# A change to a kernel

A Trainium2 kernel in Tile. Each change is traced through the code before it is run; then its result is given, and at the end why.

## The inputs

From the reference program:

~~~python
D_MODEL = 1024
BATCH = 1
SEQ = 512
DEPTH = 1
PLE_DIM = 256
EPS = 1e-6
GLA_HEADS = 4
GLA_DK = D_MODEL // 2 // GLA_HEADS
GLA_DV = D_MODEL // GLA_HEADS
GLA_RANK = 16
GLA_TAU = 16.0
GLA_CHUNK = 64
GLA_QK_W = GLA_HEADS * GLA_DK
GLA_V_W = GLA_HEADS * GLA_DV
ATT_GROUPS = ((128, 1), (512, 4), (2048, 16))
ATT_HEADS_PER_GROUP = 4
ATT_HEAD_DIM = 128
N_ATT_GROUPS = len(ATT_GROUPS)
N_ATT_HEADS = N_ATT_GROUPS * ATT_HEADS_PER_GROUP
ATT_W = ATT_HEADS_PER_GROUP * ATT_HEAD_DIM
ATT_BLOCK = 128
REL_BUCKETS = 32
REL_MAX_DIST = 2048
D_FF = 4 * D_MODEL
NEG_INF = -1e30
SPLIT_SIZES = (GLA_QK_W, GLA_QK_W, GLA_V_W, GLA_V_W, GLA_RANK,
               N_ATT_GROUPS * 3 * ATT_W, 2 * D_MODEL)
IN_COLS = sum(SPLIT_SIZES)
kernel_name = "hybrid_gla_dilated_attn_gated_block"
_drawn_inputs = setup_inputs
def setup_inputs(seed: int = 0) -> dict:
    key = jax.random.key(seed)
    ks = jax.random.split(key, 20)
    def nrm(k, shape, scale):
        return jax.random.normal(k, shape, jnp.float32) * scale
    return {
        "x": nrm(ks[0], (BATCH, SEQ, D_MODEL), 1.0),
        "p": nrm(ks[1], (DEPTH, BATCH, SEQ, PLE_DIM), 1.0),
        "ln1": 1.0 + nrm(ks[2], (DEPTH, D_MODEL), 0.02),
        "w_in": nrm(ks[3], (DEPTH, D_MODEL, IN_COLS), D_MODEL ** -0.5),
        "w_a2": nrm(ks[4], (DEPTH, GLA_RANK, GLA_QK_W), GLA_RANK ** -0.5),
        "b_a": nrm(ks[5], (DEPTH, GLA_QK_W), 0.1),
        "gla_gn": 1.0 + nrm(ks[6], (DEPTH, GLA_V_W), 0.02),
        "w_o_gla": nrm(ks[7], (DEPTH, GLA_V_W, D_MODEL), GLA_V_W ** -0.5),
        "w_o_attn": nrm(ks[8], (DEPTH, ATT_W, D_MODEL), ATT_W ** -0.5),
        "w_out": nrm(ks[9], (DEPTH, D_MODEL, D_MODEL), D_MODEL ** -0.5),
        "ln2": 1.0 + nrm(ks[10], (DEPTH, D_MODEL), 0.02),
        "w_mlp1": nrm(ks[11], (DEPTH, D_MODEL, D_FF), D_MODEL ** -0.5),
        "w_mlp2": nrm(ks[12], (DEPTH, D_FF, D_MODEL), D_FF ** -0.5),
        "ln3": 1.0 + nrm(ks[13], (DEPTH, D_MODEL), 0.02),
        "w_pp": nrm(ks[14], (DEPTH, PLE_DIM, D_MODEL), PLE_DIM ** -0.5),
        "w_pg": nrm(ks[15], (DEPTH, D_MODEL, D_MODEL), D_MODEL ** -0.5),
        "rel_bias": nrm(ks[16], (REL_BUCKETS, N_ATT_HEADS), 0.5),
        "ln_f": 1.0 + nrm(ks[17], (D_MODEL,), 0.02),
    }
def setup_inputs(seed=0):
    import zlib
    import numpy as np
    out = dict(_drawn_inputs(seed))
    spreads = {}
    factors = {'ln1': 4.029,
     'b_a': 3.896,
     'gla_gn': 8.0,
     'ln2': 12.282,
     'ln3': 200.0,
     'ln_f': 23.689,
     'rel_bias': 2.988,
     'p': 8.0,
     'w_pp': 8.0,
     'w_pg': 8.0}
    for name, (base, spread) in spreads.items():
        noise = np.random.default_rng([zlib.crc32(name.encode()), seed]).standard_normal(out[name].shape)
        drawn = base * np.exp(spread * noise) if base else spread * noise
        out[name] = __import__('jax').numpy.asarray(drawn.astype(out[name].dtype))
    for name, factor in factors.items():
        out[name] = (out[name] * factor).astype(out[name].dtype)
    return out
~~~

## The kernel

This version passes the check below. Parts that the changes do not touch are left out, as marked.

~~~python
import math
from contextlib import ExitStack
import numpy as np
import concourse.bass as bass
import concourse.tile as tile
from concourse import mybir
from concourse._compat import with_exitstack
F32 = mybir.dt.float32
F32R = mybir.dt.float32r
I32 = mybir.dt.int32
AF = mybir.ActivationFunctionType
OP = mybir.AluOpType
AX = mybir.AxisListType
PSUM = bass.MemoryType.PSUM
DRAM = bass.MemoryType.DRAM
P = 128
T = 512
D = 1024
KC = D // P
EPS = 1e-6
NEG = -1e30
HD_SCALE = 128 ** -0.5
NS = 4
GQ, GK, GV, GR, GHA, ATT, GATE = 0, 512, 1024, 2048, 3072, 3088, 7696
def att_col(g, which):
    return ATT + (g * 3 + which) * 512
QUADS = ("quad", "quadh", "quadt", "quadw", "quadk")
TIGHTS = ("og",)
CHAINED = ("r", "gb", "ga", "og", "wo")
MLP2 = (("A11", 0), ("S1", 0), ("A11", 1), ("A11", 2), ("S2", 0), ("S1", 1), ("A11", 3), ("S4", 0), ("S2", 1), ("S1", 2),
        ("A12", 0), ("S4", 1), ("S2", 2), ("S1", 3), ("A12", 1), ("S4", 2), ("S2", 3), ("A12", 2), ("S3", 0), ("S4", 3),
        ("S3", 1), ("S3", 2), ("S3", 3), ("A12", 3), ("A22", 0), ("A22", 1), ("A22", 2), ("A22", 3))
XOF = {"A11": "B11", "S1": "T1", "S2": "T2", "S4": "B22", "A12": "B21", "S3": "T3", "A22": "T4"}
SEVEN = (0, 1, 2, 3)
STORED = tuple(("S1", c) for c in SEVEN) + (("S3", 0), ("S3", 1))
def weight_units():
    u = []
    def fm(name, src, col, n, row=0):
        for j in range(n):
            u.append((f"{name}.{j}", "fm", src, row, col + j * P))
    def quad(name, src, col, kind="quad", chunk=0):
        for m, k in ((0, 0), (1, 0), (1, 1), (0, 1)):
            u.append((f"{name}.A{m + 1}{k + 1}", kind, src, 2 * chunk + k, col + m * (256 if kind == "quadt" else P)))
    def quadk(name, src, cs):
        for m, k in ((0, 0), (1, 0), (1, 1), (0, 1)):
            for i in range(2):
                u.append((f"{name}.A{m + 1}{k + 1}.{i}", "quadk", src, (4 * k + 2 * i) * P, cs[m]))
    def quadw(name, src, cs, chunk=0):
        for m, k in ((0, 0), (1, 0), (1, 1), (0, 1)):
            for i in range(2):
                u.append((f"{name}.A{m + 1}{k + 1}.{i}", "quadw", src, 4 * chunk + 2 * i + k, cs[m]))
# ... lines 52 to 64 left out
    quadw("r", "w_in", (GR, GR + 512))
    quadw("gb", "w_in", (GATE + D, GATE + D + 512))
    quadw("ga", "w_in", (GATE, GATE + 512))
    quadk("og", "w_o_gla", (0, 512))
    u.append(("pp0.0", "tm", "w_pp", 0, 0))
    quadk("wo", "w_out", (0, 512))
    u.append(("pp1.0", "tm", "w_pp", 0, 512))
    for q in range(8):
        quad(f"m1q{q}", "w_mlp1", q * 512, "quadh")
    for c in SEVEN:
        quadw(f"m2c{c}", "w_mlp2", (0, 512), c)
    quadk("pg", "w_pg", (0, 512))
    return u
UNITS = weight_units()
UNIT = {u[0]: i for i, u in enumerate(UNITS)}
STAGES = (("A11", "B11", "a"), ("S1", "T1", "c"), ("A22", "T4", "d"), ("S2", "T2", "a"), ("A12", "B21", "b"),
          ("S4", "B22", "c"), ("S3", "T3", "a"))
BEGIN = {0: (((0, 0), "a"),), 1: (((1, 1), "c"),), 2: (((1, 0), "d"),), 3: (((0, 1), "a"),)}
END = {4: (((0, 0), "b"),), 5: (((0, 1), "c"),), 6: (((1, 1), "a"), ((1, 0), "a"))}
WIDE = (("A11", "B11", "a"), ("S1", "T1", "c"), ("S2", "T2", "a"), ("A12", "B21", "b"), ("S3", "T3", "a"),
        ("S4", "B22", "c"), ("A22", "T4", "a"))
TIGHT = tuple(WIDE[i] for i in (0, 1, 3, 2, 4, 5, 6))
BEGINS = {"A11": ((0, 0), "a"), "S1": ((1, 1), "c"), "S2": ((0, 1), "a")}
ENDS = {"A12": ((0, 0), "b"), "S3": ((1, 1), "a"), "S4": ((0, 1), "c"), "A22": ((1, 0), "a")}
LATE = tuple(WIDE[i] for i in (0, 1, 2, 5, 4, 3, 6))
SUMS = {"S1": ("A21", "A22"), "S4": ("A12",), "S3": ("A11", "A21")}
def wide_order(name):
    return LATE if name == "pg" else TIGHT if name in TIGHTS else WIDE
def operand_order():
    names = []
    for name, kind, *_ in UNITS:
        if name == f"m2c{SEVEN[0]}.A11.0":
            names += [f"m2c{c}.{a}.{i}" for a, c in MLP2 for i in range(2)]
        elif name.startswith("m2c"):
            continue
        elif kind not in QUADS:
            names.append(name)
        elif name.endswith("A11"):
            names += [f"{name[:-3]}{a}" for a, _, _ in STAGES]
        elif name.endswith("A11.0"):
            names += [f"{name[:-5]}{a}.{i}" for a, _, _ in wide_order(name[:-6]) for i in range(2)]
    return names
def operand_kind(name):
    if name not in UNIT:
        q, _, what = name.partition(".")
        name = f"{q}.A11{what[2:]}"
    return UNITS[UNIT[name]][1]
OPERANDS = operand_order()
OPERAND = {n: i for i, n in enumerate(OPERANDS)}
EARLY = {}
def early():
    after_wide = False
    for n, i in OPERAND.items():
        q, _, what = n.partition(".")
        if what == "S1":
            EARLY.setdefault(max(i - (4 if after_wide else 6), 0), []).append((n, f"{q}.A21", f"{q}.A22"))
            after_wide = False
        elif q.startswith("m2c") and (what[:2], int(q[3:])) in STORED:
            continue
        elif q == "pg" and what[:2] in SUMS:
            EARLY.setdefault(i - 4, []).append((n.replace("S4", "E4"), *(f"pg.{a}.{what[3:]}" for a in SUMS[what[:2]])))
        elif what[:3] == "S1." and q.startswith("m2c"):
            EARLY.setdefault(i - 3, []).append((n, f"{q}.A21.{what[3:]}", f"{q}.A22.{what[3:]}"))
        elif what[:3] == "S3." and q.startswith("m2c"):
            EARLY.setdefault(i - 3, []).append((n, f"{q}.A11.{what[3:]}", f"{q}.A21.{what[3:]}"))
        elif what[:3] == "S1.":
            EARLY.setdefault(i - 4, []).append((n, f"{q}.A21.{what[3:]}", f"{q}.A22.{what[3:]}"))
            after_wide = True
        elif what[:3] == "S3.":
            EARLY.setdefault(i - (5 if q in CHAINED else 2), []).append((n, f"{q}.A11.{what[3:]}", f"{q}.A21.{what[3:]}"))
early()
C_LN2, C_LN3, C_BA, C_GN, C_LN1, C_LO, C_N = 0, 8, 16, 20, 28, 36, 38
W0, W12 = 384, 256
NU, NW, PIECE, WAYS = 68, 5, 8, 2
GOPS, LAG = 4, 3
RESTS3 = {(0, 1): 1, (1, 1): 1, (0, 0): 1, (1, 0): 5}
SPARE = {"q2": 2, "v12": 3, "gk": 2, "gv": 2, "m1q4": 3, "m1q5": 2, "m1q6": 2}
PAD, SHIFT = 128, 32
NRAW = 8
LAST = 256
NWARM = 8
@with_exitstack
def block_kernel(ctx, tc, xT, x, ws, pT, wts, wha, wa2, vec, lnf, rel, onehot, ident_d, mask_d, out):
    nc = tc.nc
    V, S, TE, SY, GP = nc.vector, nc.scalar, nc.tensor, nc.sync, nc.gpsimd
    xtok = x
    const = ctx.enter_context(tc.tile_pool(name="const", bufs=1))
    st = ctx.enter_context(tc.tile_pool(name="st", bufs=2))
    wst = ctx.enter_context(tc.tile_pool(name="wst", bufs=NRAW))
    wsp = ctx.enter_context(tc.tile_pool(name="wsp", bufs=1))
    ar = ctx.enter_context(tc.tile_pool(name="ar", bufs=NU))
    mm = ctx.enter_context(tc.tile_pool(name="mm", bufs=4, space=PSUM))
    sm = ctx.enter_context(tc.tile_pool(name="sm", bufs=4, space=PSUM))
    dr = ctx.enter_context(tc.tile_pool(name="dr", bufs=1, space=DRAM))
    ctx.enter_context(tc.manual_schedule())
    def u32(name="u"):
        return ar.tile([P, T], F32, tag="u", name=name)
    def u32r(name="ur"):
        return ar.tile([P, T], F32R, tag="u", name=name)
    def mmt():
        return mm.tile([P, T], F32, tag="mm", name="mmt")
    def smt():
        return sm.tile([P, T], F32, tag="sm", name="smt")
    side, later = [], []
    pace, since, together, ways = [2048], [0], [1], [WAYS]
    def step(columns=None):
        if later:
            later.pop(0)()
        since[0] += columns or together[0] * pace[0]
        n = min(together[0], len(side))
        if n and since[0] >= n * pace[0]:
            since[0] = (since[0] - n * pace[0]) % pace[0]
            for _ in range(n):
                g = side.pop(0)
                if next(g, "end") != "end":
                    side.insert(min(ways[0] - 1, len(side)), g)
    def drain():
        while side or later:
            step()
    ready, raw = {}, {}
    done = [-4]
    def load(name):
        w = wst.tile([P, 1024], F32, tag="w", name="w")
        SY.dma_start(w, stored[name] if name in stored else wts[UNIT[name]])
        return w
    def prepare(i):
        name = OPERANDS[i]
        if i % SPARE.get(name.partition(".")[0], len(OPERANDS) + 1) == 1:
            next(spare[0], None)
        for n, a, *others in EARLY.get(i, ()):
            w = raw[n] = load(a)
            for b in others:
                GP.dma_start(w, wts[UNIT[b]], accum_op=OP.add)
        if name in UNIT or name in stored:
            raw[name] = load(name)
    stored = {}
    def store(name):
        q, _, what = name.partition(".")
        a, b = ("A21", "A22") if what[1] == "1" else ("A11", "A21")
        t = stored[name] = dr.tile([P, 1024], F32, name=name.replace(".", "_"))
        SY.dma_start(t, wts[UNIT[f"{q}.{a}{what[2:]}"]])
        def accumulate():
            GP.dma_start(t, wts[UNIT[f"{q}.{b}{what[2:]}"]], accum_op=OP.add, max_dma_last_dim=1024)
        return accumulate
    def stores():
        names = [f"m2c{c}.{op}.{i}" for op, c in STORED for i in range(2)]
        todo = [store(name) for name in names[:2]]
        yield
        for name in names[2:]:
            todo.append(store(name))
            yield
            todo.pop(0)()
            yield
        for f in todo:
            f()
            yield
    spare = [stores()]
    def sums(i):
        q, _, what = OPERANDS[i].partition(".")
        if q.startswith("m2c") or (q in CHAINED and what[:3] == "S4.") or (q in TIGHTS and what[:3] == "S2."):
            return
        elif what[:3] in ("S2.", "S4."):
            a, b = ("S1", "A11") if what[1] == "2" else ("S2", "E4" if q == "pg" else "A12")
            w = raw[OPERANDS[i]] = raw[f"{q}.{a}{what[2:]}"]
            V.tensor_tensor(w, w, raw[f"{q}.{b}{what[2:]}"], op=OP.add)
        elif what == "S2":
            w = raw[f"{q}.S2"] = raw[f"{q}.S1"]
            V.tensor_tensor(w, w, raw[f"{q}.A11"], op=OP.add)
            w = raw[f"{q}.S3"] = raw[f"{q}.A11"]
            GP.dma_start(w, wts[UNIT[f"{q}.A21"]], accum_op=OP.add)
        elif what == "S4":
            w = raw[f"{q}.S4"] = raw[f"{q}.S2"]
            V.tensor_tensor(w, w, raw[f"{q}.A12"], op=OP.add)
    def split_weights(tag, i, bufs):
        t = wsp.tile([P, 1024 + PAD], F32R, tag=tag, name=tag, bufs=bufs)
        o = SHIFT if operand_kind(OPERANDS[i]) in ("quad", "quadh", "quadt") else 0
        return t[:, o:o + 1024]
    def split_into(lo, x, hi, col):
        if col is None:
            V.tensor_tensor(lo, x, hi.bitcast(F32), op=OP.subtract)
        else:
            V.scalar_tensor_tensor(out=lo, in0=x, scalar=col, in1=hi.bitcast(F32), op0=OP.mult, op1=OP.subtract)
    def fetch(upto):
        while done[0] < min(upto, len(OPERANDS) - 1):
            i = done[0] = done[0] + 1
            if i >= 0:
# ... lines 251 to 254 left out
                q, _, what = OPERANDS[i].partition(".")
                for a, b, c in (("S1", "S2", "A11"), ("S2", "S4", "A12")):
                    if what[:3] == a + "." and (q.startswith("m2c") or (q in CHAINED and a == "S2") or q in TIGHTS):
                        w = raw[f"{q}.{b}{what[2:]}"] = raw[OPERANDS[i]]
                        GP.dma_start(w, wts[UNIT[f"{q}.{c}{what[2:]}"]], accum_op=OP.add)
            if 0 <= i + 1 < len(OPERANDS):
                w = raw[OPERANDS[i + 1]]
# ... lines 262 to 268 left out
    def weight(name, ahead=NW - 3):
        fetch(OPERAND[name] + ahead)
        return ready[name]
    def run(mms, n=PIECE, shared=False):
        for i in range(0, len(mms), n):
            for o, l, r, a, b in mms[i:i + n]:
                TE.matmul(o, lhsT=l, rhs=r, start=a, stop=b, skip_group_check=shared)
            step(n * r.shape[-1])
    def three(ps, pairs):
        res, n = [], len(pairs)
        for i, ((lh, ll), (rh, rl)) in enumerate(pairs):
            res += [(ps, lh, rh, i == 0, False), (ps, lh, rl, False, False), (ps, ll, rh, False, i == n - 1)]
        return res
    def cols(t, c):
        return t[0][:, c], t[1][:, c]
    def fm(name, rhs, off=0, w=None, ps=None, piece=PIECE):
        w = w or weight(name)
        ps = ps or mmt()
        run(three(ps, [(cols(w, slice(off + i * P, off + (i + 1) * P)), rhs[i]) for i in range(len(rhs))]), piece)
        return ps
    def tmaj(name, n, lhs, evac, tts=range(4), piece=PIECE, last=None, make=mmt, at=None):
# ... lines 290 to 292 left out
        for tt in tts:
# ... lines 294 to 296 left out
            if at:
                run(mms, piece)
                fetch(OPERAND[f"{name}.{n - 1}"] + at[tt])
            elif tt != last:
                run(mms, piece)
            else:
# ... lines 303 to 306 left out
    HT = T // 2
    def halves(t):
        return slice(t * HT, (t + 1) * HT)
    def strassen(name, xo, finish, tm=False, scale=1.0, extra=None):
        bank, sums = {}, {}
        def stage(op, xname, b):
# ... lines 313 to 317 left out
            for pr in range(4):
                xh, xl = xo(xname, pr)
                for n in range(2):
# ... lines 321 to 327 left out
                    for i, (l, r) in enumerate(three):
                        mms.append((o, l, r, fresh and not mms, pr == 3 and i == 2))
            run(mms, shared=True)
        def begin(c, b):
            def go():
                sums[c] = u32()
                S.activation(sums[c], bank[b], AF.Copy, scale=-scale if c[0] else scale)
            later.insert(0, go)
        def end(c, b):
            later.append(lambda: finish(*c, sums[c], bank[b]))
        for i, s in enumerate(STAGES):
            stage(*s)
            for c, b in BEGIN.get(i, ()):
                begin(c, b)
            for c, b in END.get(i, ()):
                end(c, b)
            if extra:
                extra(i)
    def wide(name, xo, finish, base=None, piece=3, extra=None, first=False, last=None):
        bank, sums = {}, {}
        def begin(m, t, n, b):
            def go():
                if base:
                    return base(m, t, n, bank[b][n], sums)
                sums[m, t, n] = u32()
                S.activation(sums[m, t, n], bank[b][n], AF.Copy, scale=-1.0 if m else 1.0)
            return go
        def end(m, t, n, b):
            return lambda: finish(m, t, n, sums.get((m, t, n)), bank[b][n])
        for i, (op, xname, b) in enumerate(wide_order(name)):
            fresh = b not in bank
            if fresh:
                bank[b] = [smt() if b == "b" else mmt() for _ in range(2)]
            def products(n, pr, v=slice(0, 512)):
                wh, wl = weight(f"{name}.{op}.{pr // 2}")
                xh, xl = xo(xname, pr)
                c, r = slice(n * P, (n + 1) * P), slice((pr % 2) * 512 + v.start, (pr % 2) * 512 + v.stop)
                return [(bank[b][n][:, v], l[:, c], w[:, r], fresh and not pr and not k, pr == 3 and k == 2)
                        for k, (l, w) in enumerate(((xh, wh), (xl, wh), (xh, wl)))]
            if last and op == "A22":
                last(products, bank[b])
                break
            begins = [begin(*BEGINS[op][0], n, BEGINS[op][1]) for n in range(2)] if op in BEGINS else []
            if name in TIGHTS and op in ("S2", "S3"):
                for n in range(2):
                    for pr in range(4):
                        run(products(n, pr), piece, shared=True)
                    later[0:0] = begins[n:n + 1]
            else:
                for pr in range(4):
                    run(products(0, pr) + products(1, pr), piece, shared=True)
                later[0:0] = begins
            if op in ENDS:
                (m, t), d = ENDS[op]
                ends = [end(m, t, n, d) for n in range(2)]
                if first:
                    later[0:0] = ends
                else:
                    later.extend(ends)
            if extra:
                extra(i)
    def add(m, out, s, ps, scale=1.0):
        if scale == 1.0:
            V.tensor_tensor(out, s, ps, op=OP.subtract if m else OP.add)
        else:
            V.scalar_tensor_tensor(out=out, in0=ps, scalar=-scale if m else scale, in1=s, op0=OP.mult, op1=OP.add)
    def split_hi(x, col=None):
        hi = u32r()
        if col is None:
            S.activation(hi, x, AF.Copy)
        else:
            S.activation(hi, x, AF.Copy, scale=col)
        return hi
    def split_lo(x, hi, col=None):
        lo = u32r()
        split_into(lo, x, hi, col)
        return hi, lo
    def split(x, col=None):
        return split_lo(x, split_hi(x, col), col)
    def split_later(x, res, j):
        def first():
            hi = split_hi(x)
            later.append(lambda: res.__setitem__(j, split_lo(x, hi)))
        later.append(first)
    def rsqrt(r, ms, n):
        v = st.tile([P, n], F32, tag=f"rv{n}", name="rv", bufs=4)
        V.tensor_scalar(v, ms, EPS, None, op0=OP.add)
        GP.tensor_tensor(r, v, mh[:, 0:n], op=OP.pow)
    def square(x):
        t = u32()
        S.activation(t, x, AF.Square, scale=1.0 / 32.0)
        return t
    def rms_tok(acc, squared=False):
        ps = smt()
        for i in range(4):
            TE.matmul(ps[:, i:i + 1], lhsT=acc[:, i * P:(i + 1) * P], rhs=ones[:, 0:1], start=True, stop=True)
        r = const.tile([P, 4], F32, name="rtok", bufs=3)
        if squared:
            V.tensor_scalar(r, ps[:, 0:4], EPS, None, op0=OP.add)
            V.reciprocal(r, r)
        else:
            rsqrt(r, ps[:, 0:4], 4)
        return r
    def rms_gen(acc, res, wait=0, gap=0, squared=False):
# ... lines 432 to 445 left out
        bc = const.tile([P, T], F32, tag="rstd", name="rstd", bufs=1)
# ... lines 447 to 449 left out
    mh = const.tile([P, 4], F32, name="mh")
    V.memset(mh, -0.5)
    warm = const.tile([P, 4], F32, name="warm")
    cv = const.tile([P, C_N], F32, name="cv")
# ... lines 454 to 463 left out
    ident = const.tile([P, P], F32, name="ident")
    SY.dma_start(ident, ident_d)
    whs = const.tile([P, KC, 32], F32, name="whs")
    SY.dma_start(whs, wha)
    ones = const.tile([P, P], F32, name="ones")
    GP.memset(ones, 1.0)
    ones_r = const.tile([P, P], F32R, name="ones_r")
# ... lines 471 to 508 left out
    mask = const.tile([P, P], I32, name="mask")
    WB = W0 + 2 * W12
    bias0, bias12 = [], []
    xn, xs, tx = [], [None] * KC, {}
    def renorm():
        for j in range(KC + 1):
            if j < KC:
                t = u32()
                V.scalar_tensor_tensor(out=t, in0=xr[j], scalar=cv[:, C_LN1 + j:C_LN1 + j + 1], in1=norm1[1],
                                       op0=OP.mult, op1=OP.mult)
                xn.append((t, split_hi(t)))
            if j:
                xs[j - 1] = split_lo(*xn[j - 1])
            yield
    def minus(o, a, b):
        V.scalar_tensor_tensor(out=o, in0=a, scalar=-1.0, in1=b, op0=OP.mult, op1=OP.subtract)
    def xsums():
        t1, t2, t3, t4 = ([u32(), u32()] for _ in range(4))
        def x(g, p, k, t):
            return xn[4 * g + 2 * p + k][0][:, halves(t)]
        def sums(f):
            for g in range(2):
                for p in range(2):
                    f(g, p, halves(p))
                yield
        def splits(name, ts):
            his = [split_hi(ts[0]), split_hi(ts[1])]
            yield
            for g in range(2):
                tx[name, g] = split_lo(ts[g], his[g])
            yield
# ... lines 540 to 558 left out
    def xs_op(name, pr):
        if name == "T3":
            return cols(xs[2 * pr], halves(1))
        if name in ("B11", "B21", "B22"):
            return cols(xs[2 * pr + int(name[1]) - 1], halves(int(name[2]) - 1))
        return cols(tx[name, pr // 2], halves(pr % 2))
    def setup():
# ... lines 566 to 593 left out
        c_dram = dr.tile([4, WB], F32, name="c_dram")
# ... lines 595 to 604 left out
        cb_dram = dr.tile([4, P, WB], F32, name="cb_dram")
# ... lines 606 to 610 left out
            def band(o, w):
                return bass.AP(tensor=base.tensor, offset=base.offset + o + 127, ap=[[WB - 1, P], [1, w]])
# ... lines 613 to 619 left out
    def cm(ap):
        return ap.rearrange("p (m c) -> p c m", c=4)
    def c3(ap):
        return ap.rearrange("p (c m) -> p c m", c=4)
    def qk0_evac(ps, scale):
        o = u32()
        V.scalar_tensor_tensor(out=o, in0=ps, scalar=scale, in1=norm1[1], op0=OP.mult, op1=OP.mult)
        return o
    def qk_cls(name, scale):
        res = []
        for j in range(4):
            o, ps = u32(), fm(f"{name}.{j}", xs)
            S.activation(c3(o), cm(ps), AF.Copy, scale=scale)
            res.append(o)
        return res
    def heads(name, scale, cls=False):
        res = [u32() for _ in range(4)]
        def finish(m, t, s, ps):
            for n in range(2):
                o, a, b = res[2 * n + m], s[:, halves(n)], ps[:, halves(n)]
                if cls:
                    o, a, b = c3(o)[:, :, t * 64:(t + 1) * 64], cm(a), cm(b)
                else:
                    o = o[:, halves(t)]
                add(m, o, a, b, scale)
        strassen(name, xs_op, finish, scale=scale)
        return res
    def values(name):
        res = {}
        def finish(m, t, s, ps):
            add(m, s, s, ps)
            res[m, t] = s
        strassen(name, xs_op, finish, tm=True)
        return res
    def whole(m, s, ps):
        if s is None:
            s = u32()
            S.activation(s, ps, AF.Copy, scale=-1.0 if m else 1.0)
        else:
            add(m, s, s, ps)
        return s
    def values_parts(name, res):
        def finish(m, t, n, s, ps):
            s = whole(m, s, ps)
            if m:
                res[m, 2 * t + n] = s
            else:
                split_later(s, res, (m, 2 * t + n))
        wide(name, xs_op, finish)
    def values_cls(name):
        v_dram = [dr.tile([T, 512], F32, name=f"v{m}_dram") for m in range(2)]
        res, left = [[], []], [8]
        def finish(m, t, n, s, ps):
            s, r = whole(m, s, ps), (2 * t + n) * P
            def put():
                S.dma_start(v_dram[m][r:r + P, :], s)
                left[0] -= 1
            later.append(put)
        def back():
            while left[0]:
                yield
            yield
            for m in range(2):
                for c in range(4):
                    v = u32()
                    GP.dma_start(v, v_dram[m].rearrange("(m c) f -> c m f", c=4)[c])
                    res[m].append(v)
                yield
# ... lines 688 to 700 left out
        def exps():
            for a, s in ((0, n0), (1, 0)):
                S.activation(q3[:, a, s:], q3[:, a, s:], AF.Exp, bias=nm[:, col + a:col + a + 1],
                             accum_out=sums[:, col + a:col + a + 1])
        later.append(exps)
    st12 = const.tile([P, 2, 16], F32, name="st12")
    st0 = const.tile([P, 2, 16], F32, name="st0")
    sn = const.tile([P, 2, 16], F32, name="sn")
    p12, p0, sn_done = [], [], []
    def scores12():
# ... lines 711 to 727 left out
        s_dram = dr.tile([8, T], F32, name="s_dram")
# ... lines 729 to 740 left out
    def scores0():
        for h in range(4):
            pss = [smt() for _ in range(2)]
            for b in (1, 2, 3, 0):
                a, lo = b % 2, 0 if b else P
                TE.matmul(pss[b // 2][:, a * 256 + lo:a * 256 + 256], lhsT=q0[h][:, b * P:(b + 1) * P],
                          rhs=k0[h][:, (b - 1) * P + lo:(b + 1) * P], start=True, stop=True)
            for bp in range(2):
                yield
                pr = u32()
                softmax(pss[bp], P if bp == 0 else 0, bias0[h], st0[:, 0, :], st0[:, 1, :], h * 4 + bp * 2, pr)
                p0.append(pr)
    cn0 = const.tile([P, 16], F32, name="cn0")
    cc = const.tile([P, 4, 4], F32, name="cc")
    def weights():
        def small(name):
            return st.tile([P, 16], F32, tag=name, name=name, bufs=1)
# ... lines 758 to 780 left out
        k_dram = dr.tile([4, T], F32, name="k_dram")
# ... lines 782 to 786 left out
    def v0_tile(b, h):
        c = b % 2 * 256 + h % 2 * P
        return v0[h // 2, b // 2][:, c:c + P]
    def pv(h):
        hs = slice(h * P, (h + 1) * P)
        def scaled(pr, col, lo):
            for a in range(2):
                V.tensor_scalar(pr[:, a * 256 + lo[a]:a * 256 + 256], pr[:, a * 256 + lo[a]:a * 256 + 256],
                                col[a], None, op0=OP.mult)
# ... lines 796 to 860 left out
    def v8(ap):
        return ap.rearrange("p (n c) -> p n c", c=64)
    ons_ = [None] * 4
    def mm3(o, l, lc, r, start, stop):
        for i, (a, b) in enumerate(((0, 0), (0, 1), (1, 0))):
            TE.matmul(o, lhsT=l[a][:, lc], rhs=r[b], start=start and i == 0, stop=stop and i == 2)
    def gla(h):
# ... lines 868 to 879 left out
        dec = st.tile([P, 8], F32, tag=f"dec{h}", name="dec", bufs=1)
        dab = st.tile([P, 4], F32, tag=f"dab{h}", name="dab", bufs=1)
# ... lines 882 to 956 left out
        for half in range(2):
            sq.append(st.tile([P, 2], F32, tag="gsq", name="gsq", bufs=4))
            r.append(st.tile([P, 2], F32, tag="grs", name="grs", bufs=4))
            on.append(u32())
        def outs(half):
            po.append(smt())
            for a in range(2):
                p = 2 * half + a
                c = slice(p * P, (p + 1) * P)
                o = po[half][:, a * 256:(a + 1) * 256]
                mm3(o, atr, c, vh[p], True, p == 0)
                if p:
                    mm3(o, qps, c, (ss[p][:, 0:256], ss[p][:, 256:512]), False, True)
        def sums(half):
            for a in range(2):
                c = slice(a * 256, (a + 1) * 256)
                S.activation(on[half][:, c], po[half][:, c], AF.Square, scale=1.0 / 16.0,
                             accum_out=sq[half][:, a:a + 1])
        def scaled(half):
            for a in range(2):
                c = slice(a * 256, (a + 1) * 256)
                S.activation(on[half][:, c], po[half][:, c], AF.Copy, scale=r[half][:, a:a + 1])
# ... lines 979 to 992 left out
    def gla_late(h):
        while h and gla_steps[h - 1] < 7:
            yield
        for _ in gla(h):
            gla_steps[h] += 1
            yield
# ... lines 999 to 1022 left out
    class Parts:
        def __init__(self, blk):
            self.blk, self.raw, self.op = blk, {}, {}
# ... lines 1026 to 1044 left out
        def splits(self, ops, lag=1):
            his, n = {}, len(ops)
            def step(i):
                def go():
                    if 0 < i <= n:
                        his[ops[i - 1]] = split_hi(self.raw[ops[i - 1]])
                    if i > lag:
                        o = ops[i - lag - 1]
                        self.op[o] = split_lo(self.raw[o], his[o])
                    if i < n:
                        self.sum(*ops[i])
                return go
            return [step(i) for i in range(n + lag + 1)]
        def get(self, name, pr):
            return cols(self.op[name, pr // 2], halves(pr % 2))
    def turned(src, blk, m, t, col=None, make=smt):
        banks = []
        def turn():
            for g in range(2):
                banks.append(make())
                for p in range(2):
                    for n in range(2):
                        i = 2 * g + p
                        TE.transpose(banks[g][:, p * 256 + n * P:p * 256 + (n + 1) * P],
                                     src[m, t, n][:, i * P:(i + 1) * P], ident)
        def copies(g):
            def go():
                o = blk[m, t, g] = u32()
                if col is None:
                    S.activation(o, banks[g], AF.Copy)
                else:
                    for p in range(2):
                        c = col + 4 * m + 2 * g + p
                        S.activation(o[:, halves(p)], banks[g][:, halves(p)], AF.Copy, scale=cv[:, c:c + 1])
            return go
# ... lines 1080 to 1109 left out
    def slower():
        pace[0] = 4096
        yield
    side.append(slower())
    side.extend(gla_late(h) for h in range(4))
    values_parts("gv", gv)
    pace[0] = 3072
    y_dram = dr.tile([KC, P, T], F32, name="y_dram")
    def evac_oa(j):
        def put(tt, ps):
            y = u32()
            S.activation(y, ps, AF.Copy)
            S.dma_start(y_dram[4 * j + tt], y)
        return lambda tt, ps: later.append(lambda: put(tt, ps))
    for j in range(2):
        tmaj(f"oa{j}", 2, lambda k, tt: cols(oa[k], slice(tt * P, (tt + 1) * P)), evac_oa(j), at=((1, 1, 2, 2), (1, 2, 2, 3))[j])
    def rest():
        pass
    rg, tb, ga = {}, {}, {}
    def silu(m, t, n, s, ps):
        s = whole(m, s, ps)
        def act():
            g = u32()
            S.activation(g, s, AF.Sigmoid)
            def mult():
                V.tensor_tensor(s, s, g, op=OP.mult)
                rg[m, 2 * t + n] = s
            later.append(mult)
        later.append(act)
    def sigmoid(res):
        def finish(m, t, n, s, ps):
            if s is None:
                o = u32()
                S.activation(o, ps, AF.Sigmoid, scale=-1.0)
                res[m, t, n] = o
            else:
                add(m, s, s, ps)
                def act():
                    S.activation(s, s, AF.Sigmoid)
                    res[m, t, n] = s
                later.append(act)
        return finish
    DONE = [(0, 0), (1, 1), (0, 1), (1, 0)]
# ... lines 1153 to 1167 left out
    def og_operands():
        for i, f in enumerate(gparts.splits([(x, g) for _, x, _ in wide_order("og") for g in range(2)])):
            while i // 2 >= limit[0] or len(gla_done) < (2 if i < 4 else 4):
                yield
            f()
            yield
# ... lines 1174 to 1177 left out
    def faster(i):
        if i == 1:
            pace[0], ways[0] = 1536, 2
    wide("gb", xs_op, sigmoid(tb), extra=faster)
    def room(i):
        if i >= 4:
            limit[0] += 1
# ... lines 1185 to 1192 left out
    def og_op(name, pr):
        while (name, 1) not in gparts.op:
            step()
        return gparts.get(name, pr)
    def arrange(m, t, src, blk, parts, names, rests, col=None):
        if (m, t) == (1, 1):
            if src is mixed:
                later.extend(lambda k=k: pt.__setitem__(k, split(pt[k])) for k in range(2))
            return
        later.extend([rest] * rests[m, t] + turned(src, blk, m, t, col))
        if t:
            later.extend(turned(src, blk, 1, 1, col))
        later.extend(parts.splits([(name, g) for name in names[m, t] for g in range(2)], LAG))
# ... lines 1206 to 1208 left out
    def onto_mix(m, t, n, s, ps):
# ... lines 1210 to 1216 left out
        if n:
            for i in range(2):
                later.append(lambda i=i: V.tensor_tensor(mixed[m, t, i], mixed[m, t, i], tb[m, t, i], op=OP.add))
            arrange(m, t, mixed, mblk, mparts, {(0, 0): ["B11"], (0, 1): ["T1", "T2"], (1, 0): ["B21", "T3", "B22", "T4"]},
                    {(0, 0): 12, (0, 1): 7, (1, 0): 9})
    wide("og", og_op, onto_mix, piece=2, first=True)
    pp_dram = dr.tile([2 * 4, P, T], F32, name="pp_dram")
    def embed(j, make):
        def evac(tt, ps):
            y = u32()
            S.activation(y, ps, AF.Copy)
            SY.dma_start(pp_dram[4 * j + tt], y)
        weight(f"pp{j}.0", 2)
        tmaj(f"pp{j}", 1, lambda k, tt: cols(pt[k], slice(tt * P, (tt + 1) * P)), evac, piece=1, make=make)
    embed(0, smt)
    x2, norm2, pps = {}, [], []
    def x_rows(m, t, n):
        r = (2 * t + n) * P
        return xtok[r:r + P, m * 512:(m + 1) * 512]
    def begin_x(m, t, n, ps, sums):
        o = sums[m, t, n] = x2[m, t, n] = u32()
        S.activation(o, ps, AF.Copy, scale=-1.0 if m else 1.0)
        GP.dma_start(o, x_rows(m, t, n), accum_op=OP.add)
    for n in range(2):
        x2[1, 0, n] = u32()
        GP.dma_start(x2[1, 0, n], x_rows(1, 0, n))
    def stats():
        for _ in range(16):
            yield
        ss = const.tile([P, 8], F32, name="ss1")
# ... lines 1247 to 1250 left out
        r, n = (const.tile([P, 4], F32, name=name) for name in ("r2", "n2"))
        V.scalar_tensor_tensor(out=r, in0=ss[:, 0:4], scalar=EPS, in1=ss[:, 4:8], op0=OP.add, op1=OP.add)
        V.reciprocal(r, r)
        V.tensor_scalar(n, r, -1.0, None, op0=OP.mult)
        norm2.extend([r, n])
    blk = {}
    xparts = Parts(blk)
    def onto_x(m, t, n, s, ps):
        add(m, x2[m, t, n], x2[m, t, n], ps)
        if n:
            arrange(m, t, x2, blk, xparts, {(0, 0): ["B11"], (0, 1): ["T1", "T2"], (1, 0): ["T4", "B21", "B22", "T3"]},
                    {(0, 0): 8, (0, 1): 7, (1, 0): 5}, C_LN2)
    def mix_op(name, pr):
        while (name, 1) not in mparts.op:
            step()
        return mparts.get(name, pr)
    wide("wo", mix_op, onto_x, base=begin_x, piece=2, first=True)
    embed(1, mmt)
    side.append(stats())
    hb, hx, second = {}, {}, []
    def x1_op(name, pr):
        while (name, 1) not in xparts.op:
            step()
        return xparts.get(name, pr)
    def quad(q):
        def finish(m, t, s, ps):
            add(m, s, s, ps)
            def positive():
                V.tensor_scalar(s, s, 0.0, None, op0=OP.max)
            def act():
                S.activation(s, s, AF.Square)
                hb[q, m, t] = s
            later.extend([positive, act])
        strassen(f"m1q{q}", x1_op, finish, extra=between(q))
    def between(q):
        def extra(i):
            if q == 7 and i == 1:
                side.append(hid_operands())
        return extra
    def hid_operands():
        def less(o, a, b):
            V.tensor_tensor(o, a, b, op=OP.subtract)
        ts = {}
        for op, c in MLP2:
            name = XOF[op]
            while len(hx) >= 6 and not second:
                yield
            while not all((2 * c + g, k, t) in hb for g in range(2) for k in range(2) for t in range(2)):
                yield
            b11, b12, b21, b22 = ([hb[2 * c + g, k, t] for g in range(2)] for k in range(2) for t in range(2))
            src = {"B11": b11, "B21": b21, "B22": b22}.get(name)
            if src is None:
                if name == "T1":
# ... lines 1304 to 1306 left out
                for g in range(2):
                    if name == "T1":
                        less(src[g], b11[g], b12[g])
                    elif name == "T2":
                        minus(src[g], src[g], b22[g])
                    elif name == "T4":
                        minus(src[g], src[g], b21[g])
                    else:
# ... lines 1315 to 1326 left out
    x3, ss3 = {}, const.tile([P, 8], F32, name="ss3")
    def onto(m, t, n, ps):
        o, c = x2[m, t, n], 2 * t + n
        V.scalar_tensor_tensor(out=o, in0=ps, scalar=norm2[m][:, c:c + 1], in1=o, op0=OP.mult, op1=OP.add)
    blk3 = {}
    gate_parts = Parts(blk3)
    def final(m, t, n, ps, bank):
        x, c = x2[m, t, n], 4 * m + 2 * t + n
        def go():
            onto(m, t, n, ps)
            sq = u32()
            S.activation(sq, x, AF.Square, scale=1.0 / 32.0, accum_out=ss3[:, c:c + 1])
        later.append(go)
        if n:
            names = {(1, 1): ["B22"], (0, 0): ["B11", "T1", "T2", "T3"], (1, 0): ["B21", "T4"]}.get((m, t), [])
            later.extend([rest] * RESTS3[m, t] + turned(x2, blk3, m, t, C_LN3, bank))
            later.extend(gate_parts.splits([(name, g) for name in names for g in range(2)], LAG))
    def last_inputs():
        for i in range(8):
            t = u32()
            GP.dma_start(t, pp_dram[i])
            pps.append(t)
        for g in range(2):
            t = u32()
            GP.dma_start(t, lnf[:, g * 512:(g + 1) * 512].to_broadcast([P, 512]))
            lnb.append(t)
    def m2_seven():
        bank, s, u, w = {}, [], [], []
        of = {"A11": ("p", smt), "S1": ("c", smt), "S2": ("a", mmt), "S4": ("d", mmt), "A12": ("b", smt),
              "S3": ("x", mmt), "A22": ("x", mmt)}
        def p_done(n):
            s.append(u32())
            S.activation(s[n], bank["p"][n], AF.Copy)
        def a_done(n):
            u.append(u32())
            V.tensor_tensor(u[n], s[n], bank["a"][n], op=OP.add)
        def c_done(n):
            w.append(u32())
            V.tensor_tensor(w[n], u[n], bank["c"][n], op=OP.add)
        def onto_w(m):
            return lambda n: onto(m, 1, n, w[n])
        def onto_u(n):
            onto(1, 0, n, u[n])
        def onto_s(n):
            onto(0, 0, n, s[n])
        last = SEVEN[-1]
        after = {("A11", last): [p_done], ("S2", last): [a_done, c_done], ("A12", 2): [onto_w(0)], ("S4", last): [(0, 1, "d", smt)],
                 ("S3", 1): [onto_w(1)], ("S3", last): [(1, 1, "x", mmt)], ("A12", last): [onto_s, (0, 0, "b", smt), onto_u],
                 ("A22", last): [(1, 0, "x", smt)]}
        for op, c in MLP2:
            b, make = of[op]
# ... lines 1378 to 1380 left out
            for pr in range(4):
# ... lines 1382 to 1385 left out
                for n in range(2):
                    o = slice(n * P, (n + 1) * P)
                    for k, (l, v) in enumerate(((xh, wh), (xl, wh), (xh, wl))):
                        mms.append((bank[b][n], l[:, o], v[:, r], fresh and not pr and not k, pr == 3 and k == 2))
                run(mms, 3, shared=True)
            for f in after.get((op, c), ()):
                for n in range(2):
                    if callable(f):
                        later.append(lambda f=f, n=n: f(n))
                    else:
                        final(*f[:2], n, bank[f[2]][n], f[3])
            if (op, c) == ("S3", last):
                last_inputs()
    pace[0] = 4608
# ... lines 1400 to 1403 left out
    def norm3():
        r, n, v = (const.tile([P, 4], F32, name=n) for n in ("rt3", "nt3", "st3"))
        V.tensor_tensor(v, ss3[:, 0:4], ss3[:, 4:8], op=OP.add)
        rsqrt(r, v, 4)
        V.tensor_scalar(n, r, -1.0, None, op0=OP.mult)
        rt3.extend([r, n])
    later.append(norm3)
    def gate_op(name, pr):
        while (name, 1) not in gate_parts.op:
            step()
        return gate_parts.get(name, pr)
    ss2 = const.tile([P, 12], F32, name="ss2")
    sp2 = const.tile([P, 4], F32, name="sp2")
    fr = const.tile([P, 4], F32, name="fr")
    def gate(ps, n, tt):
        sg = u32()
        S.activation(sg[:, 0:n], ps[:, 0:n], AF.Sigmoid, scale=rt3[1][:, tt:tt + 1])
        return sg
    def gated(sg, i, c):
        n = c.stop - c.start
        V.tensor_tensor(sg[:, 0:n], sg[:, 0:n], pps[i][:, c], op=OP.mult)
        V.tensor_tensor(x2t[i][:, c], x2t[i][:, c], sg[:, 0:n], op=OP.add)
    def squares(sg, i, c, col):
        n = c.stop - c.start
        S.activation(sg[:, 0:n], x2t[i][:, c], AF.Square, scale=1.0 / 32.0, accum_out=ss2[:, col:col + 1])
    def scale_out(tt, col):
        V.tensor_scalar(sp2[:, tt:tt + 1], ss2[:, col:col + 1], sp2[:, tt:tt + 1], None, op0=OP.add)
        GP.tensor_tensor(fr[:, tt:tt + 1], sp2[:, tt:tt + 1], mh[:, 0:1], op=OP.pow)
        o = u32()
        S.activation(o, x2t[tt], AF.Copy, scale=fr[:, tt:tt + 1])
        (S if tt == 1 else SY).dma_start(out[tt * P:(tt + 1) * P, 0:512], o)
    def put(tt, c):
        n = c.stop - c.start
        o = u32()
        V.scalar_tensor_tensor(out=o[:, 0:n], in0=x2t[4 + tt][:, c], scalar=fr[:, tt:tt + 1], in1=lnb[1][:, c],
                               op0=OP.mult, op1=OP.mult)
        SY.dma_start(out[tt * P:(tt + 1) * P, 512 + c.start:512 + c.stop], o[:, 0:n])
    whole_row = slice(0, 512)
    def row_end(m, tt):
        if m:
            scale_out(tt, 4 + tt)
            put(tt, whole_row)
        else:
            V.tensor_scalar(sp2[:, tt:tt + 1], ss2[:, tt:tt + 1], EPS, None, op0=OP.add)
            V.tensor_tensor(x2t[tt], x2t[tt], lnb[0], op=OP.mult)
    def onto_rows(m, t, n, s, ps):
        add(m, s, s, ps)
        tt = 2 * t + n
        i = 4 * m + tt
        later.append(lambda: S.activation(s, s, AF.Sigmoid, scale=rt3[0][:, tt:tt + 1]))
        if n:
            for k in range(2):
                later.append(lambda k=k: gated(ss[i - 1 + k], i - 1 + k, whole_row))
                later.append(lambda k=k: squares(ss[i - 1 + k], i - 1 + k, whole_row, i - 1 + k))
            rows = [lambda k=k: row_end(m, tt - 1 + k) for k in range(2)]
            if m:
                held.extend(rows)
            else:
                later.extend(held + rows)
        ss[i] = s
    ss, held = {}, []
    parts = [slice(0, LAST), slice(LAST, 512)]
    def last_rows(products, bank):
        for n in range(2):
            for pr in range(4):
                run(products(n, pr), 2, shared=True)
            if n == 0:
                sg = gate(bank[0], 512, 0)
                later.insert(0, lambda: gated(sg, 4, whole_row))
                later.insert(1, lambda: squares(sg, 4, whole_row, 4))
                later.append(lambda: row_end(1, 0))
        sgs = [gate(bank[1][:, c], LAST, 1) for c in parts]
        while later:
            later.pop(0)()
        for k, c in enumerate(parts):
            gated(sgs[k], 5, c)
            if k:
                V.tensor_scalar(sp2[:, 1:2], ss2[:, 8:9], sp2[:, 1:2], None, op0=OP.add)
            squares(sgs[k], 5, c, 8 + k)
        scale_out(1, 9)
        for c in parts:
            put(1, c)
    wide("pg", gate_op, onto_rows, piece=2, first=True, last=last_rows)
def _bucket(n):
    max_exact = 16
    nf = np.maximum(n, 1).astype(np.float32)
    large = max_exact + (np.log(nf / max_exact) / np.log(2048 / max_exact) * 16).astype(np.int32)
    large = np.minimum(large, 31)
    return np.where(n < max_exact, n, large).astype(np.int32)
def _onehot():
    o = np.zeros((33, W0 + 2 * W12), np.float32)
    j = np.arange(W0)
    d = 255 - j
    row = np.where((d >= 0) & (d <= 128), _bucket(np.maximum(d, 0)), 32)
    o[row, j] = 1.0
    j = np.arange(W12)
    d = 127 - j
    b4 = _bucket(np.maximum(d, 0) * 4)
    o[np.where(d >= 0, b4, 32), W0 + j] = 1.0
    o[np.where((d >= 0) & (d % 4 == 0), b4, 32), W0 + W12 + j] = 1.0
    return o
def _layout(inputs):
    f = {k: np.asarray(v) for k, v in inputs.items()}
    src = {k: f[k][0] for k in ("w_in", "w_o_gla", "w_o_attn", "w_out", "w_mlp1", "w_mlp2", "w_pp", "w_pg")}
    wts = np.empty((len(UNITS), P, 1024), np.float32)
    for i, (_, kind, s, r, c) in enumerate(UNITS):
        w = src[s]
        if kind == "fm":
            a = w[r:r + D, c:c + P].reshape(8, P, P).transpose(1, 0, 2)
        elif kind in ("tm", "quadk"):
            a = w[r:r + 2 * P, c:c + 512].reshape(2, P, 512).transpose(1, 0, 2)
        elif kind == "quadw":
            a = w.reshape(-1, 2, P, w.shape[1])[r // 2 * 2:r // 2 * 2 + 2, r % 2, :, c:c + 512].transpose(1, 0, 2)
        elif kind == "quadt":
            a = w.reshape(4, 2, P, -1)[:, r, :, c:c + 256].transpose(1, 0, 2)
        else:
            a = w.reshape(2, 4, P, -1)[r] if kind == "quadh" else w[r // 2 * D:(r // 2 + 1) * D].reshape(4, 2, P, -1)[:, r % 2]
            a = a[..., c:c + 3 * P]
            a = np.stack([a[..., :P], a[..., 2 * P:]], axis=2).transpose(1, 0, 2, 3)
        wts[i] = a.reshape(P, 1024)
    wha = np.zeros((P, KC, 32), np.float32)
    wha[:, :, :16] = src["w_in"][:, GHA:GHA + 16].reshape(KC, P, 16).transpose(1, 0, 2)
    wha[:, :, 16:] = wha[:, :, :16]
    wa2 = np.tile(f["w_a2"][0], (8, 1))
    vec = np.concatenate([v.reshape(-1, P).T for v in (f["ln2"][0], f["ln3"][0],
                                                       f["b_a"][0], f["gla_gn"][0], f["ln1"][0])]
                         + [np.tile(np.repeat(np.float32([[0, 1], [1, -1]]), 16, axis=0), (4, 1))], axis=1)
    c = att_col(0, 0)
    start = src["w_in"][:, c:c + NS * P].reshape(KC, P, NS * P)
    return {
# ... lines 1534 to 1536 left out
        "pT": np.ascontiguousarray(f["p"][0, 0].T),
        "wts": wts,
        "wha": wha,
        "wa2": wa2,
# ... lines 1541 to 1547 left out
def kernel(**inputs):
# ... lines 1549 to 1552 left out
    for name, a in _layout(inputs).items():
        arrays[f"in_{name}_dram"] = a
        args.append(nc.dram_tensor(f"in_{name}_dram", a.shape, mybir.dt.from_np(a.dtype), kind="ExternalInput").ap())
    args.append(nc.dram_tensor("out_0_dram", (T, D), F32, kind="ExternalOutput").ap())
# ... lines 1557 to 1561 left out
~~~

## The check

Each version is built for the chip and then run in the instruction-level simulator with its race detector on. The run must end, and the outputs must be finite and agree with the reference within bounds. A version can fail by a data race, a semaphore race, a deadlock, NaN or inf, wrong values, a read of memory that it has not written, or a refusal by the build. The simulator fills memory that was never written with NaN and refuses most reads of bytes that still belong to an earlier tile. Tile gives a tile its slot at its first write; tiles of one tag take their slots in the order in which the code first writes them, while other ready work may be reordered; a deadlock over slots is found when the kernel is built.

## Change 1, to the kernel above

~~~diff
--- before.py
+++ after.py
@@ -25,8 +25,8 @@
 def att_col(g, which):
     return ATT + (g * 3 + which) * 512
 QUADS = ("quad", "quadh", "quadt", "quadw", "quadk")
-TIGHTS = ("og",)
-CHAINED = ("r", "gb", "ga", "og", "wo")
+TIGHTS = ("og", "pg")
+CHAINED = ("r", "gb", "ga", "og", "wo", "pg")
 MLP2 = (("A11", 0), ("S1", 0), ("A11", 1), ("A11", 2), ("S2", 0), ("S1", 1), ("A11", 3), ("S4", 0), ("S2", 1), ("S1", 2),
         ("A12", 0), ("S4", 1), ("S2", 2), ("S1", 3), ("A12", 1), ("S4", 2), ("S2", 3), ("A12", 2), ("S3", 0), ("S4", 3),
         ("S3", 1), ("S3", 2), ("S3", 3), ("A12", 3), ("A22", 0), ("A22", 1), ("A22", 2), ("A22", 3))
@@ -86,10 +86,8 @@
 TIGHT = tuple(WIDE[i] for i in (0, 1, 3, 2, 4, 5, 6))
 BEGINS = {"A11": ((0, 0), "a"), "S1": ((1, 1), "c"), "S2": ((0, 1), "a")}
 ENDS = {"A12": ((0, 0), "b"), "S3": ((1, 1), "a"), "S4": ((0, 1), "c"), "A22": ((1, 0), "a")}
-LATE = tuple(WIDE[i] for i in (0, 1, 2, 5, 4, 3, 6))
-SUMS = {"S1": ("A21", "A22"), "S4": ("A12",), "S3": ("A11", "A21")}
 def wide_order(name):
-    return LATE if name == "pg" else TIGHT if name in TIGHTS else WIDE
+    return TIGHT if name in TIGHTS else WIDE
 def operand_order():
     names = []
     for name, kind, *_ in UNITS:
@@ -121,8 +119,6 @@
             after_wide = False
         elif q.startswith("m2c") and (what[:2], int(q[3:])) in STORED:
             continue
-        elif q == "pg" and what[:2] in SUMS:
-            EARLY.setdefault(i - 4, []).append((n.replace("S4", "E4"), *(f"pg.{a}.{what[3:]}" for a in SUMS[what[:2]])))
         elif what[:3] == "S1." and q.startswith("m2c"):
             EARLY.setdefault(i - 3, []).append((n, f"{q}.A21.{what[3:]}", f"{q}.A22.{what[3:]}"))
         elif what[:3] == "S3." and q.startswith("m2c"):
@@ -191,10 +187,9 @@
         name = OPERANDS[i]
         if i % SPARE.get(name.partition(".")[0], len(OPERANDS) + 1) == 1:
             next(spare[0], None)
-        for n, a, *others in EARLY.get(i, ()):
+        for n, a, b in EARLY.get(i, ()):
             w = raw[n] = load(a)
-            for b in others:
-                GP.dma_start(w, wts[UNIT[b]], accum_op=OP.add)
+            GP.dma_start(w, wts[UNIT[b]], accum_op=OP.add)
         if name in UNIT or name in stored:
             raw[name] = load(name)
     stored = {}
@@ -224,7 +219,7 @@
         if q.startswith("m2c") or (q in CHAINED and what[:3] == "S4.") or (q in TIGHTS and what[:3] == "S2."):
             return
         elif what[:3] in ("S2.", "S4."):
-            a, b = ("S1", "A11") if what[1] == "2" else ("S2", "E4" if q == "pg" else "A12")
+            a, b = ("S1", "A11") if what[1] == "2" else ("S2", "A12")
             w = raw[OPERANDS[i]] = raw[f"{q}.{a}{what[2:]}"]
             V.tensor_tensor(w, w, raw[f"{q}.{b}{what[2:]}"], op=OP.add)
         elif what == "S2":
@@ -1426,9 +1421,10 @@
     def squares(sg, i, c, col):
         n = c.stop - c.start
         S.activation(sg[:, 0:n], x2t[i][:, c], AF.Square, scale=1.0 / 32.0, accum_out=ss2[:, col:col + 1])
-    def scale_out(tt, col):
+    def root(tt, col):
         V.tensor_scalar(sp2[:, tt:tt + 1], ss2[:, col:col + 1], sp2[:, tt:tt + 1], None, op0=OP.add)
         GP.tensor_tensor(fr[:, tt:tt + 1], sp2[:, tt:tt + 1], mh[:, 0:1], op=OP.pow)
+    def first_half(tt):
         o = u32()
         S.activation(o, x2t[tt], AF.Copy, scale=fr[:, tt:tt + 1])
         (S if tt == 1 else SY).dma_start(out[tt * P:(tt + 1) * P, 0:512], o)
@@ -1441,8 +1437,8 @@
     whole_row = slice(0, 512)
     def row_end(m, tt):
         if m:
-            scale_out(tt, 4 + tt)
-            put(tt, whole_row)
+            root(tt, 4 + tt)
+            later.append(lambda: both(tt))
         else:
             V.tensor_scalar(sp2[:, tt:tt + 1], ss2[:, tt:tt + 1], EPS, None, op0=OP.add)
             V.tensor_tensor(x2t[tt], x2t[tt], lnb[0], op=OP.mult)
@@ -1459,8 +1455,12 @@
             if m:
                 held.extend(rows)
             else:
-                later.extend(held + rows)
+                later.extend(rows + held)
+                held.clear()
         ss[i] = s
+    def both(tt):
+        first_half(tt)
+        put(tt, whole_row)
     ss, held = {}, []
     parts = [slice(0, LAST), slice(LAST, 512)]
     def last_rows(products, bank):
@@ -1480,7 +1480,8 @@
             if k:
                 V.tensor_scalar(sp2[:, 1:2], ss2[:, 8:9], sp2[:, 1:2], None, op0=OP.add)
             squares(sgs[k], 5, c, 8 + k)
-        scale_out(1, 9)
+        root(1, 9)
+        first_half(1)
         for c in parts:
             put(1, c)
     wide("pg", gate_op, onto_rows, piece=2, first=True, last=last_rows)
~~~

### Trace

1. The hunks, in order.
 - `TIGHTS` and `CHAINED` gain "pg". This touches its weight order, its `EARLY` offsets, the chained accumulates and the per-bank loop in `wide`.
 - `LATE` and `SUMS` go, so `wide_order("pg")` is `TIGHT`.
 - The pg branch of `early()` goes, with its E4 tiles.
 - `prepare` unpacks `(n, a, b)`. `sums` loses E4.
 - `scale_out` becomes `root` (sp2, fr) and `first_half` (a `u` tile and a DMA to `out`).
 - `row_end(1, tt)` queues `both(tt)`. `onto_rows` queues `rows + held` and clears `held`.
 - `last_rows` calls `root(1, 9)` and `first_half(1)`.

2. Stage order. `WIDE` is A11, S1, S2, A12, S3, S4, A22. Old `LATE` gave A11, S1, S2, S4, S3, A12, A22. `TIGHT` gives A11/a, S1/c, A12/b, S2/a, S3/a, S4/c, A22/a. Does each sum still take the right partial products? (0,0) copies a after A11 and adds b. (1,1) copies c after S1 and adds a after S3. (0,1) copies a after A11+S2 and adds c after S1+S4. Bank a at A22 holds A11+S2+S3+A22, as before. The algebra is unchanged.

3. Is bank a read before it is overwritten?
 - The A11 begins go to the front of `later`. S1 has 4 trips of 6 matmuls in pieces of 2, so 12 steps, and both pop before S2.
 - S2 takes the TIGHTS branch. n=0 runs 4 × 2 = 8 steps, then begin 0 goes to the front. n=1 runs 8 steps and pops it. Begin 1 goes to the front and pops at the first step of S3 n=0, which writes only `bank["a"][0]`. S3 n=1 writes `a[1]` after that.
 - The S1 begins pop during A12, before S4 rewrites c.
 - The S3 ends are first in line for S4's 12 steps, before A22 writes a.
 Each read precedes the next write in code order, so Tile has the dependency to place.

4. Weight operands, with pg.A11.0 = 0: S1 = 2,3; A12 = 4,5; S2 = 6,7; S3 = 8,9; S4 = 10,11; A22 = 12,13. S1 is loaded at `i - 4` = -2,-1 and S3 at `i - 5` = 3,4. Who writes `raw["pg.S2.0"]`? After S1.0 is handled, `w = raw[f"{q}.{b}{what[2:]}"] = raw[OPERANDS[i]]` sets it and accumulates A11.0, since q is in TIGHTS. This is at i=2, and S2.0 is read at i+1=6. S4.0 is set at i=6 through `q in CHAINED and a == "S2"` and read for 10. `sums` returns early for both, so nothing is added twice. S2 = S1+A11 and S4 = S2+A12, as before.

5. Are the chained accumulates ordered against the splits? Each is traced after the splits of the same tile, in the printed part of `fetch`. Lines 251-254 and 262-268 are left out. A DMA that reads earlier bytes needs the completion semaphore rather than queue order, by the Trainium skill's DMA page; here both touch a Tile tile, and Tile places the waits.

6. Do raw weight slots (8) suffice? The lookahead of `prepare` is in left-out lines; `done = [-4]` suggests four. On that reading, operand 0 finds A11 ×2, S1 ×2, S3 ×2 and A12.0, which is 7. Later points hold 6 or fewer, and E4 no longer takes two. The total fits within 8.

7. Does the n-outer loop reread a split weight too late? At S2.1 (7), `weight` fetches to 9, and the split-ahead touches 10. n=1 returns to S2.0 (6). Operands 6 to 10 are five tiles, equal to `NW = 5`. For S3 it is 8 to 12. The buffer counts passed to `split_weights` are in left-out lines, so this is tight but not exceeded as far as printed.

8. Unpacking `for n, a, b in EARLY`: every remaining append has two addends after the name. This closes.

9. `gate_op("B21")` is now needed at stage 3. Can it loop for ever? B21 and T4 come from `final(1, 0)`, whose items are already in `later` before `norm3`. Each `step()` pops one, so the loop ends.

10. Do `u` slots overflow at that point? B11 and T1 have had their last matmul readers. Live at most: x2 8, pps 8, lnb 2, blk3 8, raw sums 8, operands T2, T3, B22, B21, T4 at 4 each = 20, and sums 4. That is 58 of 68, with some sums' lines left out.

11. PSUM. Bank b takes two `sm` slots at its first matmul, now in stage 3. Other `smt` users are m2's banks and the `turned` banks. Its first product calls `gate_op("B21")` before any matmul, so the (1,0) turn and copies are already issued, and none follow. a and c take the four `mm` slots as before.

12. Is rt3 filled before use? A12's end is now first, but at the front of the queue it does only `add(m, s, s, ps)`. The sigmoid is appended behind `norm3`, and its `rt3[0][...]` is evaluated when popped. The direct `gate(bank[0], 512, 0)` in `last_rows` follows T4's readiness, and 8 steps first pop at most the two S4 ends and then `norm3`. Filled in time.

13. The rows. Ends come as (0,0), (1,1), (0,1).
 - (0,0), n=1: `rows + held` is the two m=0 rows, with `held` empty.
 - (1,1): `held` gets `row_end(1,2)` and `row_end(1,3)`.
 - (0,1): `rows + held` runs `row_end(0,2)`, `row_end(0,3)`, then the held pair.
 Would the old order have broken? `held + rows` would read sp2[:,2] before its write; the swap closes that. The list sum is built before `held.clear()`. The (1,1) squares (columns 6, 7) were appended earlier in the FIFO than the (0,1) rows, so ss2 is written first.

14. `both` is defined after `row_end` but before `wide("pg", ...)`, so the closure resolves. `tt` is `row_end`'s own parameter. Does `both` always run? `while later: later.pop(0)()` also drains what it appends. x2t[tt] is multiplied by lnb[0] in `row_end(0, tt)`, before `first_half` reads it. fr is written by `root` before it.

15. Last pass. `row_end(1, 0)` is appended after the inserted `gated(sg, 4)` and `squares(..., 4)`. sp2[:,0] comes from the (0,0) rows. For row 1, sp2[:,1] holds ss2[1]+EPS, then adds column 8, then `root(1, 9)` adds 9. `first_half(1)` and two `put`s write distinct columns of `out`. Operands and engines are those of the former `scale_out`; GpSimd touches SBUF only.

16. Weighing. No fault was found. The riskiest access is the begin copy of bank a between S2 and S3, closed by `later[0:0] = begins[n:n + 1]`. Next is the read of sp2 by held rows, closed by `later.extend(rows + held)`. The remaining doubt is slot pressure in left-out lines. The forecast is a pass.

Verdict before the run: it passes the check (chance of passing: 88 in 100).

### Result

The version passed the check.

## Why change 1 passed

A near version read memory that it had not written, or went out of bounds:

~~~text
RuntimeError: Attempt to read data for sbuf tensor sp2_9273 (id: 1553) accessed memory that's uninitialized
~~~

From that version to this one:

~~~diff
--- before.py
+++ after.py
@@ -1456,5 +1456,6 @@
                 held.extend(rows)
             else:
-                later.extend(held + rows)
+                later.extend(rows + held)
+                held.clear()
         ss[i] = s
     def both(tt):
~~~

Change 1 moves pg to `TIGHT`, so the ends come as (0,0), (1,1), (0,1). The (1,1) end puts `row_end(1, 2)` and `row_end(1, 3)` in `held`. Both call `root`, which reads `sp2[:, tt:tt + 1]`. Only `row_end(0, tt)` first writes that column, and for tt 2 and 3 it is queued by the (0,1) end, now last. `later.extend(rows + held)` puts the writers first.

The near version has `held + rows`. There `row_end(1, 2)` is popped first and reads column 2 of sp2 unwritten, which fits the message naming `sp2_9273`. The message does not name the instruction, so column 2 is likely.

The earlier kernel used `held + rows` safely. `LATE` ended (0,1) first, with `held` empty, then (1,1), then (0,0), so columns 2 and 3 were already written when the held rows ran.

`held.clear()` looks inert here: no later m=0 end calls `onto_rows`, since A22 goes through `last_rows`. The clear alone was not run.

The deciding rule is the checker's: memory never written may as a rule not be read by a VectorE instruction such as the one in `root`. It comes from the check's description and the message. The order comes from the code.

On a chip. No chip run of this version is shown, and a pass in the simulator leaves that open.

The trace in hindsight. The forecast was right. Step 13 decided it: it ran the three ends in order and asked what `held + rows` would read, naming sp2 column 2. The near run's message names the same tensor, though not the column.

Step 12 is false in "first pop at most the two S4 ends and then `norm3`". When B21 becomes ready, two split items precede `norm3` in `later`, so S1's 12 steps pop it, long before the S4 ends exist. Its conclusion stands.

Step 6 is false, on its own reading, in "Later points hold 6 or fewer": operand 1 finds A11.1, S1 ×2, S3 ×2 and A12 ×2, which is 7 again. That is still within 8.

Steps 5, 6, 7 and 10 rested on left-out lines or a guessed lookahead. The pass settles that weight buffers and `u` slots suffice, though not the counts of 7, five and 58.

To carry over. When a change reorders stages whose finish callbacks fill a hold list, list the finish order anew and check that each held reader is queued behind the first writer of every column it reads.
